# A change to a kernel

A Trainium2 kernel in raw Bass. Each change is traced through the code before it is run; then its result is given, and at the end why.

## The inputs

From the reference program:

~~~python
D_MODEL = 1024
BATCH = 1
SEQ = 512
DEPTH = 1
N_META = 16
BLOCK = 128
LEAD = BLOCK
FOX_HD = 64
FOX_HEADS = D_MODEL // FOX_HD
FOX_W = FOX_HEADS * FOX_HD
RET_HEADS = 4
RET_DK = D_MODEL // (2 * RET_HEADS)
RET_DV = 2 * RET_DK
RET_QK = RET_HEADS * RET_DK
RET_V = RET_HEADS * RET_DV
D_FF = ((8 * D_MODEL // 3 + 127) // 128) * 128
IN_SIZES = (FOX_W, FOX_W, FOX_W, FOX_HEADS, RET_QK, RET_QK, RET_V, RET_V, D_MODEL, D_MODEL)
N_IN = sum(IN_SIZES)
IN_SPLITS = [int(s) for s in np.cumsum(IN_SIZES)[:-1]]
EPS = 1e-6
GN_EPS = 1e-5
ROPE_BASE = 10000.0
FORGET_BIAS_INIT = 3.0
NEG = -1e30
_first_inputs = first_inputs
_narrow_inputs = first_inputs
CHUNK = 64
EPS_2 = 1e-5
N_BRANCH = 2
GMLP_BLOCK = 128
GMLP_WIDTH = 1024
GMLP_GROUPS = 8
GMLP_GDIM = GMLP_WIDTH // GMLP_GROUPS
SSM_INNER = 2 * D_MODEL
SSM_HEAD_DIM = 64
SSM_HEADS = SSM_INNER // SSM_HEAD_DIM
SSM_GROUPS = 4
SSM_HPG = SSM_HEADS // SSM_GROUPS
SSM_STATE = 128
SSM_CONV = 4
SSM_CHUNK = CHUNK
def setup_inputs(seed=0):
    out = dict(first_inputs(seed))
    for name, value in second_inputs(seed + 1).items():
        if name != "x":
            out[name + "_2"] = value
    for name, value in third_inputs(seed + 2).items():
        if name != "x":
            out[name + "_3"] = value
    return out
def setup_inputs(seed=0):
    import zlib
    import numpy as np
    out = dict(_drawn_inputs(seed))
    spreads = {}
    factors = {}
    for name, (base, spread) in spreads.items():
        noise = np.random.default_rng([zlib.crc32(name.encode()), seed]).standard_normal(out[name].shape)
        drawn = base * np.exp(spread * noise) if base else spread * noise
        out[name] = jnp.asarray(drawn.astype(out[name].dtype))
    for name, factor in factors.items():
        out[name] = (out[name] * factor).astype(out[name].dtype)
    return out
~~~

## The kernel

This version passes the check below. Parts that the changes do not touch are left out, as marked.

~~~python
from contextlib import ExitStack
import numpy as np
import concourse.bass as bass
from concourse import mybir
F32 = mybir.dt.float32
ALU = mybir.AluOpType
ACT = mybir.ActivationFunctionType
AX = mybir.AxisListType
P = 128
T = 512
META = 16
TM = T + META
HALF = TM // 2
NT = T // P
D = 1024
# ... lines 16 to 55 left out
    def wait(self, n=None):
# ... lines 57 to 63 left out
        self.first = stream.slots_planned
        self.loads = list(stream.loads)
        self.groups = slots // ksplit
# ... lines 67 to 100 left out
        self.used = ctx.enter_context(nc.semaphore("weight_slots_used"))
        self.loads = [0] * WEIGHT_SLOTS
        self.slots_planned = 0
        self.plans = []
        self.at = 0
# ... lines 106 to 114 left out
class Kernel:
    def __init__(self, nc, ctx):
        self.nc, self.ctx = nc, ctx
        self.sems = Semaphores(nc, ctx, 146)
        self.own_act, self.own_dve, self.own_pool = (Own(ctx.enter_context(nc.semaphore(f"own_{name}"))) for name in ("act", "dve", "pool"))
        self.stream = WeightStream(nc, ctx)
        self.ps = ctx.enter_context(nc.psum_tensor("psum", [P, 8 * T], F32))
        self.ident, self.ones, self.head_ones, self.causal = (self.sb(ctx, name, P) for name in ("identity", "ones", "head_ones", "causal_mask"))
        self.vectors = self.sb(ctx, "vector_columns", VECTOR_ROWS)
        self.eps = {value: self.sb(ctx, f"eps_{i}", 1) for i, value in enumerate((1e-6, 1e-5))}
# ... lines 125 to 129 left out
    def bank(self, b, width=T, rows=P, at=0):
        return self.ps[0:rows, b * T + at:b * T + at + width]
    def wide(self, b, width, rows=P):
        return self.bank(b, rows=rows) if width == T else self.ps[0:rows, b * T:(b + 2) * T].rearrange("p (h n) -> p h n", n=T)[:, :, 0:HALF]
# ... lines 134 to 138 left out
    def __init__(self, K, X, U, gain, eps, made, width=T, bank=6):
        self.K, self.X, self.U, self.gain, self.eps, self.made, self.width, self.first_bank = K, X, U, gain, eps, made, width, bank
# ... lines 141 to 146 left out
        self.unscaled, self.squared, self.added, self.summed, self.rooted = take(KD), take(KD), take(KD - 1), take(1), take(1)
# ... lines 148 to 166 left out
        act.activation(self.u(c), self.x(c), ACT.Copy, scale=self.gain(c)).then_inc(self.unscaled.h, 1)
# ... lines 168 to 187 left out
        K, own = self.K, self.K.own_act.of(act)
        r = self.r() if self.width == T else split(self.r())
        act.wait_ge(*self.summed(1))
        own(act.activation(r, K.wide(self.first_bank, self.width), ACT.Ln, scale=1.0 / D, bias=K.eps[self.eps][:, :]))
        own.wait()
        act.activation(r, r, ACT.Exp, scale=-0.5).then_inc(self.rooted.h, 1)
class ScaledNorm(TileNorm):
# ... lines 195 to 198 left out
        self.squared, self.added, self.summed, self.rooted, self.scaled = take(KD), take(KD - 3), take(1), take(1), take(KD)
# ... lines 200 to 206 left out
        act.activation(self.u(c), self.x(c), ACT.Copy, scale=self.gain(c)).then_inc(self.unscaled.h, 1)
# ... lines 208 to 218 left out
    def scale_dve(self, dve, done):
        dve.wait_ge(*self.rooted(1))
        self.scale_tiles_dve(dve, self.r(), done)
# ... lines 222 to 227 left out
class DoubleNorm(ScaledNorm):
# ... lines 229 to 236 left out
        self.squared, self.added, self.summed, self.rooted, self.scaled = take(KD), take(KD - 3), take(2), take(3), take(KD)
# ... lines 238 to 243 left out
        K = self.K
# ... lines 245 to 251 left out
        act.activation(self.second_square(c), self.x(c), ACT.Square, scale=self.gain(c)).then_inc(self.squared.h, 1)
        if c == 0:
            act.wait_ge(*self.gained(1))
        act.activation(self.u(c), self.x(c), ACT.Copy, scale=self.K.gains[:, c:c + 1]).then_inc(self.unscaled.h, 1)
# ... lines 256 to 275 left out
        K, own, r, second = self.K, self.K.own_act.of(act), self.first_r, self.second_r
        act.wait_ge(*self.summed(1))
        own(act.activation(r, K.bank(6), ACT.Ln, scale=1.0 / D, bias=K.eps[self.eps][:, :]))
        own.wait()
        act.activation(second, r, ACT.Exp, scale=-1.0).then_inc(self.rooted.h, 1)
        act.wait_ge(*self.rooted(1))
        act.activation(r, r, ACT.Exp, scale=-0.5).then_inc(self.rooted.h, 1)
        act.wait_ge(*self.weighed(1))
        own(act.activation(second, second, ACT.Ln, scale=1.0 / D, bias=K.eps[self.second_eps][:, :]))
        own.wait()
        act.activation(second, second, ACT.Exp, scale=-0.5).then_inc(self.rooted.h, 1)
    def scale_dve(self, dve, done):
        K, own, first, second = self.K, self.K.own_dve.of(dve), self.first_r, self.second_r
        dve.wait_ge(*self.rooted(1))
        dve.wait_ge(*self.summed(2))
        dve.tensor_tensor(second, second, K.bank(7), ALU.mult).then_inc(self.weighed.h, 1)
        dve.wait_ge(*self.rooted(3))
        own(dve.tensor_tensor(second, second, first, ALU.mult))
        own.wait()
        self.scale_tiles_dve(dve, second, done)
# ... lines 296 to 298 left out
class FeedForward:
    BANK = {1: 6, 2: 0, 6: 1, 3: 2, 4: 3, 5: 4, 7: 5}
    UP_ORDER, DOWN_ORDER = (1, 2, 3, 6, 5, 7, 4), (1, 2, 6, 5, 7, 3, 4)
    def __init__(self, K, X, U, up, down, norm, width=T, conv=None, out=None):
        self.K, self.X, self.U, self.up, self.down, self.norm, self.width, self.conv, self.out = K, X, U, up, down, norm, width, conv, out
        self.next = self.follower = self.tables = None
# ... lines 305 to 311 left out
        self.made = take(KD)
# ... lines 313 to 316 left out
    def work(self, at, width=None):
        return self.K.work[:, at:at + (self.H if width is None else width)]
    def hidden(self, a, part=None):
        at = a * self.width
# ... lines 321 to 332 left out
        at = self.BANK[m] * T
# ... lines 334 to 339 left out
    def sync(self, sp):
        K = self.K
# ... lines 342 to 345 left out
        if self.out is not None:
            written = K.sems.take(16 * KD)
            for j in range(KD):
                sp.wait_ge(*self.made(j + 1))
# ... lines 350 to 357 left out
    def sums_pool(self, pool, plan, k):
        K, own = self.K, self.K.own_pool.of(pool)
        n, pairs = self.weights_of(plan, k)
        at = plan.slot_of(k) * SLOT
        a = K.stream.ring[:, at:at + pairs * 4 * P].rearrange("p (q j i n) -> p q j i n", j=2, i=2, n=P)
        a11, a12, a21, a22 = (a[:, :, j, i, :] for i in range(2) for j in range(2))
        s1, s2, s4 = (by(self.work(self.sum_at(n, i), pairs * P), P) for i in range(3))
        plan.wait_full(pool, k)
        if n > 1:
            pool.wait_ge(K.stream.used, self.up.first + n)
        own(pool.tensor_tensor(s1, a21, a22, ALU.add))
        own.wait()
        own(pool.tensor_tensor(s2, s1, a11, ALU.subtract))
        pool.tensor_tensor(a21, a11, a21, ALU.subtract)
        own.wait()
        pool.tensor_tensor(s4, a12, s2, ALU.subtract).then_inc(self.weight_sums.h, 1)
    def hidden_sums_pool(self, pool, p):
        own = self.K.own_pool.of(pool)
# ... lines 376 to 397 left out
    def first_pe(self, pe):
        K, norm, up = self.K, self.norm, self.up
        up.wait_full(pe, 0)
        if self.width == T:
            pe.wait_ge(*norm.made(6))
# ... lines 403 to 416 left out
    def strassen_pe(self, pe, plan, k, j, order, right):
        K, up = self.K, plan is self.up
        n, pairs = self.weights_of(plan, k)
        first, last_part = k % plan.ksplit == 0, k % plan.ksplit == plan.ksplit - 1
# ... lines 421 to 428 left out
        summed = False
        for m in order:
            if first:
                self.bank_free_pe(pe, j, m)
            if m > 2 and not summed:
                summed = True
# ... lines 435 to 441 left out
    def bank_free_pe(self, pe, j, m):
# ... lines 443 to 452 left out
        else:
            pe.wait_ge(*(self.made(2 * pairs) if pairs > 0 else self.read_all(j)))
# ... lines 455 to 538 left out
        K, norm = self.K, self.norm
# ... lines 540 to 561 left out
    def three_dve(self, dve, j, at):
        dve.wait_ge(*self.copied(j + 1))
        dve.wait_ge(*self.three(j + 1))
        dve.tensor_tensor(self.temps(at, self.u_at(2)), self.twice(self.m1()), self.banks(2, 6), ALU.add)\
           .then_inc(self.read_three.h, 1)
    def five_dve(self, dve, j, at):
        own = self.K.own_dve.of(dve)
# ... lines 569 to 583 left out
        K, own = self.K, self.K.own_dve.of(dve)
# ... lines 585 to 592 left out
        before = [own(dve.tensor_scalar(acc[ct], raw[ct], weight[ct][0], vector(K, name_b)(channel[ct]), ALU.mult, ALU.add))
                  for ct in range(2)]
# ... lines 595 to 608 left out
    def down_dve(self, dve, j, c):
        own, at, up = self.K.own_dve.of(dve), 2 * c * TM, self.up.groups
# ... lines 611 to 613 left out
        dve.wait_ge(*(self.products(up) if c == 0 else self.made(2 * c)))
# ... lines 615 to 622 left out
        self.add_half(dve, other_tokens, self.banks(3, 4)).then_inc(self.made.h, 2)
# ... lines 624 to 629 left out
        at = self.top
# ... lines 631 to 633 left out
    def __call__(self, at, width, rows=slice(0, P)):
        return self.buf[rows, at:at + width]
    def blocks(self, at, count, stride, width, rows=slice(0, P)):
# ... lines 637 to 640 left out
    def two(self, first, second, count, stride, width, rows=slice(0, P)):
# ... lines 642 to 650 left out
class Halves:
# ... lines 652 to 655 left out
        at = self.start + c * self.stride + part * self.H
        return self.buf[:, at:at + self.H]
    def tiles(self, p, count, j, part):
        return bass.AP(self.buf, self.start + (2 * p + j) * self.stride + part * self.H, [[self.pitch, P], [2 * self.stride, count], [1, self.H]])
    def sum(self, i, p, count=1):
        at = self.sums(i, p)
# ... lines 662 to 678 left out
class Sevens:
# ... lines 680 to 682 left out
    def __init__(self, K, plans, banks, sums_at, parts_at, made=None):
        self.K, self.banks, self.sums_at, self.parts_at, self.made = K, banks, sums_at, parts_at, made
# ... lines 685 to 701 left out
    def bank(self, x):
        return by(self.K.bank(self.banks[x]), self.H)
    def half_bank(self, m):
# ... lines 705 to 715 stand in the diff
        a = K.stream.ring[:, at:at + pairs * 4 * P].rearrange("p (q j i n) -> p q j i n", j=2, i=2, n=P)
        a11, a12, a21, a22 = (a[:, :, j, i, :] for i in range(2) for j in range(2))
        s1, s2, s4 = (by(K.work[:, self.weight_sum(n, i):self.weight_sum(n, i) + pairs * P], P) for i in range(3))
        plan.wait_full(pool, k)
        if n > 1:
            pool.wait_ge(*self.passed(n - 2))
        own(pool.tensor_tensor(s1, a21, a22, ALU.add))
        own.wait()
# ... lines 724 to 729 stand in the diff
            at = self.weight_sum(n, {5: 0, 6: 1, 3: 2}[m]) + p * P
            return self.K.work[:, at:at + P]
        i, kt = {1: (0, 0), 2: (0, 1), 4: (1, 1), 7: (1, 0)}[m]
        return plan.slot(k % WEIGHT_SLOTS)[:, 2 * p + kt, i * P:(i + 1) * P]
    def job_pe(self, pe, j, source, ready):
        K = self.K
        plan, c = self.jobs[j]
        for part in range(plan.ksplit):
            k = c * plan.ksplit + part
            n, pairs = self.slot(plan, k), plan.kt // 2
            first, last_part = part == 0, part == plan.ksplit - 1
            plan.wait_full(pe, k)
            for m in self.ORDER:
                if first and j:
                    self.bank_free_pe(pe, j, m)
                if m == 6:
                    pe.wait_ge(*self.weight_sums(n + 1))
                for p in range(pairs):
                    ready(pe, m, part * pairs + p)
                    last = pe.matmul(self.half_bank(m), self.left(plan, k, n, m, p), source.right(m, part * pairs + p),
                                     start=first and p == 0 and m in (1, 2, 5, 3), stop=last_part and p == pairs - 1, skip_group_check=True)
                    if p == pairs - 1 and last_part and m in (1, 6, 7):
                        last.then_inc({1: self.one, 6: self.three, 7: self.five}[m].h, 1)
                    if p == pairs - 1 and m == 4:
                        last.then_inc(K.stream.used, 1)
                    yield
    def bank_free_pe(self, pe, j, m):
# ... lines 757 to 762 left out
        elif m == 3:
            pe.wait_ge(*(self.read_all(j) if j <= self.results else self.made(2 * (j - self.results))))
# ... lines 765 to 772 left out
    def three_dve(self, dve, j, c11):
        dve.wait_ge(*self.copied(j + 1))
        dve.wait_ge(*self.three(j + 1))
        dve.tensor_tensor(self.two(c11, self.parts_at + self.H), self.twice(self.part(0)), self.bank(1), ALU.add)\
           .then_inc(self.read_three.h, 1)
    def five_dve(self, dve, j, c22):
        own = self.K.own_dve.of(dve)
# ... lines 780 to 789 left out
    def residual_dve(self, dve, j, X, tile, at):
        own, first, H = self.K.own_dve.of(dve), tile * TM, self.H
# ... lines 792 to 801 left out
        dve.tensor_tensor(other_half, other_half, self.bank(3), ALU.add).then_inc(self.made.h, 2)
# ... lines 803 to 807 left out
RET_DV = 256
PAIR_UNITS = 2 * NT
# ... lines 810 to 813 left out
class FirstMixer:
    def __init__(self, K, d, tables, X, U, plans, scratch, norm):
        self.K, self.d, self.tables, self.X, self.U, self.plans, self.scratch, self.norm = K, d, tables, X, U, plans, scratch, norm
# ... lines 817 to 819 left out
        self.made = self.s["added"]
    def places(self):
        A = self.A = Arena(self.K.work, WORK)
# ... lines 823 to 825 left out
        self.ga = A.put(KD * T)
# ... lines 827 to 833 left out
        self.meta_min, self.total = A.put(2 * PAIR_UNITS), A.put(2 * PAIR_UNITS)
        self.ngain, self.eps, self.b = A.put(1), A.put(1), A.put(1)
# ... lines 836 to 842 left out
        self.R, self.yn = self.pt, self.ncb
# ... lines 844 to 846 left out
    def take_signals(self):
        K = self.K
        self.s = {name: K.sems.take(n) for name, n in dict(
# ... lines 850 to 856 left out
            side=28, side_read_a=28, side_read_b=28, roped=8, ga_open=8,
            k_turned=4, k_scaled=4, ret_scored=4, decayed=4, qx_ready=4, states=4, stated=4, ret_out=4, deviated=4, rooted_ret=4,
            normed=4, y_back=4, gated=4, out_first=8, merged=8, weighed_b=8, added=8).items()}
    def early_sync(self, sp):
        A, S, tb = self.A, self.s, self.tables
        for k in range(3):
            self.plans["fox_q"].send(sp, k)
        sp.wait_ge(*self.norm.made(KD))
        sp.dma_start(A(self.b, 1, slice(0, FOX_HEADS)), self.d["b_forget"][0].rearrange("(h a) -> h a", a=1)).then_inc(S["loaded"].h, 16)
        for at, name, width in ((self.cos, "rope_cos", TM), (self.sin, "rope_sin", TM), (self.own_block, "own_block", T)):
            sp.dma_start(A(at, width), tb[name]).then_inc(S["loaded"].h, 16)
    def sync(self, sp):
        A, S, tb = self.A, self.s, self.tables
# ... lines 870 to 885 left out
        stream, plans = self.K.stream, self.plans
# ... lines 887 to 904 left out
        S = self.s
# ... lines 906 to 911 left out
    def gpsimd(self, pool):
        A, S, U = self.A, self.s, self.U
        pool.wait_ge(*self.norm.made(KD))
# ... lines 915 to 919 left out
        pool.tensor_copy(A(self.um, D).rearrange("p (k u m) -> p k u m", k=KD, u=PAIR_UNITS), meta).then_inc(S["turned_meta"].h, 1)
# ... lines 921 to 934 left out
    def tensor(self, pe):
        S = self.s
# ... lines 937 to 946 left out
        side = self.early_side_pe(pe)
        self.spent = 0
        self.attention_pe(pe, side)
        for _ in side:
# ... lines 951 to 1020 left out
    def square_sum_pe(self, pe, n):
# ... lines 1022 to 1032 left out
        last.then_inc(S["summed"].h, 1)
# ... lines 1034 to 1103 left out
    def scores_pe(self, pe, s):
        K, A, S = self.K, self.A, self.s
        p, _, i = self.units()[s]
# ... lines 1107 to 1155 left out
    def side_until(self, side, until):
        while self.spent < until:
            weight = next(side, None)
            if weight is None:
                break
            self.spent += weight
# ... lines 1162 to 1239 left out
    def retention_pe(self, pe):
        K, A, S = self.K, self.A, self.s
        side = self.late_side_pe(pe)
# ... lines 1243 to 1308 left out
    def scalar(self, act):
# ... lines 1310 to 1314 left out
        for n in range(2 * KD + 1):
            if n < 2 * KD:
                act.wait_ge(*self.qk_done(n))
                if n > 1:
                    act.wait_ge(*S["summed"](n - 1))
                square = self.square(n) if n < KD else split(self.square(n))
                act.activation(square, self.qk_banks(n), ACT.Square).then_inc(S["squared"].h, 1)
            if n:
                m = n - 1
                act.wait_ge(*S["summed"](m + 1))
# ... lines 1325 to 1330 left out
            if n == 2:
# ... lines 1332 to 1334 left out
                act.activation(A(self.fa, TM, H), A(self.fa, TM, H), ACT.Ln, bias=1.0).then_inc(S["logs"].h, 1)
# ... lines 1336 to 1408 left out
    def retention_act(self, act):
# ... lines 1410 to 1412 left out
        for h in range(RET_HEADS):
# ... lines 1414 to 1420 left out
            if h == 0:
                for c in range(KD):
                    ga = A(self.ga + c * T, T)
                    act.activation(ga, ga, ACT.Sigmoid, bias=V("b_gate")(c)).then_inc(S["ga_open"].h, 1)
# ... lines 1425 to 1503 left out
    def attention_dve(self, dve, own):
# ... lines 1505 to 1511 left out
        for s in range(n + 8):
            p, rel = s // PAIR_UNITS, s % PAIR_UNITS
            if s < n:
                _, h, i = units[s]
# ... lines 1516 to 1561 left out
    def total_dve(self, dve, own, p):
        A, S = self.A, self.s
        total = A(self.total + (p % 2) * PAIR_UNITS, PAIR_UNITS)
# ... lines 1565 to 1572 left out
    def tail_dve(self, dve, p):
        A, S = self.A, self.s
        dve.wait_ge(*S["weighed_all"](p + 1))
        dve.tensor_tensor(by(A(self.q + p * T, T), 64), by(self.pair_bank(p), 64),
                          spread(A(self.total + (p % 2) * PAIR_UNITS, PAIR_UNITS), 64), ALU.mult).then_inc(S["tails"].h, 1)
# ... lines 1578 to 1592 left out
    def retention_dve(self, dve, own):
# ... lines 1594 to 1597 left out
        R = [A(self.R + c * RET_DV, RET_DV) for c in range(NT)]
        for h in range(RET_HEADS):
# ... lines 1600 to 1606 left out
            for c in range(1, NT):
# ... lines 1608 to 1612 left out
                else:
                    step.then_inc(S["stated"].h, 1)
# ... lines 1615 to 1646 left out
    def late_side_dve(self, dve, ends, slot):
        K, A, S = self.K, self.A, self.s
        for end, name, c in ends:
# ... lines 1650 to 1652 left out
            ga = A(self.ga + c * T, T)
            dve.wait_ge(*self.side_done(name, c))
            dve.wait_ge(*S["ga_open"](c + 1))
            dve.tensor_tensor(ga, ga, K.bank(self.side_bank(place)), ALU.mult).then_inc(*self.side_read(place))
    def outputs_dve(self, dve, own):
# ... lines 1658 to 1672 left out
        self.next.last_add_dve(dve)
    def out_done(self, name, c):
        plan = self.plans[name]
        return plan.done(c // 2) if c % 2 else self.s["out_first"]((4 if name == "w_out1" else 0) + c // 2 + 1)
GMLP_GROUPS = 8
# ... lines 1678 to 1685 stand in the diff
    def __init__(self, K, d, tables, X, U, plans, sums, norm):
        self.K, self.d, self.tables, self.X, self.U, self.plans, self.line, self.norm = K, d, tables, X, U, plans, sums, norm
        self.V = lambda name: vector(K, name)
        self.tiles = [(name, c) for name, n in self.ORDER for c in range(n)]
        self.first = {name: self.tiles.index((name, 0)) for name, _ in self.ORDER}
# ... lines 1691 to 1697 stand in the diff
        self.u_side = Halves(U, KD * TM, 0, TM, work, at(self.u_sums))
        self.a_side = Halves(work, WORK, self.gu, T, work, at(self.gain))
        self.b_side = Halves(work, WORK, self.xs, T, work, self.b_sums)
        self.out_side = Halves(work, WORK, self.ga, T, work, at(self.u_sums))
# ... lines 1702 to 1704 left out
    def places(self):
        A = self.A = Arena(self.K.work, WORK)
        self.xs, self.bt, self.cbm = A.put(16 * T), A.put(8 * T), A.put(4 * T)
        self.ct = self.bt + 4 * T
        self.gu, self.gv, self.u_sums = A.put(KD * T), A.put(NT * D), A.put(KD * T)
        self.ab, self.seg = A.put(4 * T), A.put(4 * T)
        self.xd, self.xe = A.put(T), A.put(T)
        self.skip, self.skip_heads, self.small, self.eps, self.mask = A.put(SSM_PAIRS), A.put(SSM_HEADS), A.put(4), A.put(1), A.put(P)
        self.R = A.put(3 * P)
        self.acum_n, self.dt_n, self.end_n, self.dk = (A.put(NT * SSM_HEADS) for _ in range(4))
# ... lines 1715 to 1721 stand in the diff
        self.zs, self.sq, self.gacc = self.seg, self.ab, self.ab + 2 * T
        self.r = (self.xd, self.xe)
        self.ga, self.gb = self.gv, self.gu
    def take_signals(self):
        K = self.K
        self.s = {name: K.sems.take(n) for name, n in dict(
# ... lines 1728 to 1731 left out
            turned_w=1, w_ready=1, measured=1, rooted_v=1, normed=8, mixed=8, biased=8, gated=8,
            z_open=8, opened=16, squares=16, added=12, gsummed=4, groot=4, scaled=16, a_open=8, b_open=8, merged=4, made=8,
            u_summed=2, a_summed=1, b_summed=4, out_summed=4).items()}
    def early_sync(self, sp):
        A, S, tb, d = self.A, self.s, self.tables, self.d
        sp.wait_ge(*self.norm.made(KD))
# ... lines 1738 to 1741 left out
        sp.dma_start(A(self.mask, P), tb["causal01"]).then_inc(S["loaded"].h, 16)
        sp.dma_start(A(self.skip_heads, SSM_HEADS), d["ssm_d_2"][0].partition_broadcast(P)).then_inc(S["loaded"].h, 16)
    def sync(self, sp):
# ... lines 1745 to 1753 left out
        sp.dma_start(by(A(self.w_rows, GMLP_GROUPS * P), P), d["gmlp_ws_2"][0].rearrange("g t s -> t g s")).then_inc(S["w_loaded"].h, 16)
# ... lines 1755 to 1762 left out
        sp.wait_ge(*S["out"](SSM_PAIRS))
# ... lines 1764 to 1787 left out
    def was_read(self, place):
        return self.s[f"read{place % 3}"](place // 3 + 1)
    def free(self, pe, place):
        if place > 2:
            pe.wait_ge(*self.was_read(place - 3))
    def tile_pe(self, pe, place):
# ... lines 1794 to 1810 left out
        for kt in range(KD):
# ... lines 1812 to 1817 left out
            yield 2
    def whole_tiles_pe(self, pe, name):
        first = self.first[name]
        for place in range(first, first + dict(self.ORDER)[name]):
            for _ in self.tile_pe(pe, place):
                pass
            yield place - first
# ... lines 1825 to 1841 stand in the diff
        K, S = self.K, self.s
        self.norm.early_sum_pe(pe)
# ... lines 1844 to 1855 left out
        xs = self.first["xs"]
        for g in range(SSM_GROUPS):
            if g % 2 == 0:
                for _ in self.tile_pe(pe, xs + g // 2):
                    pass
            self.group_pe(pe, g)
        self.spent = 0
# ... lines 1863 to 1890 stand in the diff
            if m == 1:
                pe.wait_ge(*S["gated"](2 * p + 2))
# ... lines 1893 to 1932 left out
    def turn_pe(self, pe, j):
        K, A, S = self.K, self.A, self.s
        pe.wait_ge(*S["ready"](8 + j + 1))
        if j:
            pe.wait_ge(*S["carried"](j))
# ... lines 1938 to 1943 left out
    def states_pe(self, pe, j):
        K, A, S = self.K, self.A, self.s
        pe.wait_ge(*S["carried"](j + 1))
        if j:
            pe.wait_ge(*S["stated"](j))
# ... lines 1949 to 1951 left out
    def outputs_pe(self, pe, j):
        K, A, S = self.K, self.A, self.s
        pe.wait_ge(*S["stated"](j + 1))
        pe.wait_ge(*S["aged"](j + 1))
        pe.wait_ge(*S["weighted"](j + 1))
        if j > 1:
            pe.wait_ge(*S["summed"](j - 1))
        seg, ce = self.seg + (j % 2) * 2 * T, self.ab + (j % 2) * 2 * T
        for c in range(NT):
# ... lines 1961 to 1963 left out
            if c:
                for h in range(2):
                    o = K.bank(5 + j % 2)[64 * h:64 * h + 64, c * P:(c + 1) * P]
                    last = pe.matmul(o, A(self.R + (c - 1) * P + 64 * h, 64), A(ce + h * T + c * P, P), start=False, stop=True)
        last.then_inc(S["out"].h, 1)
# ... lines 1969 to 1975 stand in the diff
    def spatial_pe(self, pe, g):
        K, A, S = self.K, self.A, self.s
        pe.wait_ge(*S["normed"](g + 1))
        if g > 1:
            pe.wait_ge(*S["biased"](g - 1))
        for t in range(NT):
            last = pe.matmul(K.bank(3 + g % 2, P, P, t * P), A(self.vn + (g % 2) * T + t * P, P), A(self.w_t + g * P, P), start=True, stop=True)
        last.then_inc(S["mixed"].h, 1)
    def group_sum_pe(self, pe, g):
        K, A, S = self.K, self.A, self.s
# ... lines 1986 to 1992 stand in the diff
        pool.memset(A(self.eps, 1), 1e-5).then_inc(S["cleared"].h, 1)
        own, D = self.K.own_pool.of(pool), self.dense
        pool.wait_ge(*self.norm.scaled(KD))
        pool.wait_ge(*S["by_token"](1))
        self.u_side.first_sums(pool, own, 0, KD // 2).then_inc(S["u_summed"].h, 1)
# ... lines 1998 to 2016 stand in the diff
            g = n - self.first_slot["gate_b2"] - 1
            if 0 <= g < SSM_GROUPS:
                pool.wait_ge(*self.plans["w_proj_a"].done(3))
# ... lines 2020 to 2041 left out
    def weight_pool(self, pool, j):
# ... lines 2043 to 2047 left out
        pool.tensor_tensor(seg, seg, same(A(self.cbm + (j // 4) * T, T), 2), ALU.mult).then_inc(S["weighted"].h, 1)
    def scalar(self, act):
# ... lines 2050 to 2059 left out
        act.activation(dt, dt, ACT.Ln, bias=1.0).then_inc(S["logs"].h, 1)
# ... lines 2061 to 2064 left out
        for g in range(SSM_GROUPS):
# ... lines 2066 to 2068 left out
            act.activation(A(self.bt + g * T, T), K.bank(self.group_banks(g)[0]), ACT.Copy).then_inc(S["copied"].h, 1)
        self.decays_act(act, 0)
        ends = self.slot_ends()
        for slot in range(3 * SSM_PAIRS):
            j = slot // 3
            for place in ends.get(slot, []):
                if self.tiles[place][0] == "xs":
# ... lines 2076 to 2078 left out
            if slot % 3 == 1 and j + 1 < SSM_PAIRS:
                self.decays_act(act, j + 1)
        act.wait_ge(*S["cleared"](1))
# ... lines 2082 to 2096 stand in the diff
                self.open_act(act, j)
            else:
                self.gate_act(act, j, self.ga, 0, "a_open")
        for j in range(12, 16):
            D.one_act(act, j)
        for j in range(16, 20):
            D.one_act(act, j)
# ... lines 2104 to 2114 left out
    def gate_act(self, act, j, at, bias, name):
        plan, c = self.dense.jobs[j]
        act.wait_ge(*self.dense.read_all(j + 1))
        for t in (2 * c, 2 * c + 1):
            gate = self.A(at + t * T, T)
            act.activation(gate, gate, ACT.Sigmoid, bias=self.V("gate_bias_2")(bias + t)).then_inc(self.s[name].h, 1)
# ... lines 2121 to 2129 left out
    def silu_act(self, act, place):
        at = self.A(self.conv_at(place), T)
        act.wait_ge(*self.was_read(place))
# ... lines 2133 to 2149 left out
    def result(self, j):
        return self.zs + (j % 2) * 2 * T
    def open_act(self, act, j):
        z = self.A(self.result(j), 2 * T)
        act.wait_ge(*self.dense.read_all(j + 1))
        act.activation(z, z, ACT.Silu).then_inc(self.s["z_open"].h, 1)
    def square_act(self, act, t):
        A, S = self.A, self.s
        g = t // 4
        act.wait_ge(*S["opened"](t + 1))
        if t % 4 == 0:
            if g > 1:
                act.wait_ge(*S["gsummed"](g - 1))
            out = A(self.gacc + (g % 2) * T, T)
        else:
            if t > 2:
                act.wait_ge(*S["added"](self.adds_until(t - 2)))
            out = A(self.sq + (t % 2) * T, T)
        act.activation(out, A(self.xs + t * T, T), ACT.Square).then_inc(S["squares"].h, 1)
    def adds_until(self, t):
        return 3 * (t // 4) + t % 4
    def group_root_act(self, act, own, g):
        K, A, S = self.K, self.A, self.s
        r = A(self.r[g % 2], T)
# ... lines 2174 to 2180 stand in the diff
        K, A, S, V = self.K, self.A, self.s, self.V
        own = K.own_dve.of(dve)
        self.norm.scale_dve(dve, self.plans["dt"].done(0))
# ... lines 2184 to 2204 left out
        for slot in range(3 * SSM_PAIRS):
# ... lines 2206 to 2212 left out
            for place in ends.get(slot, []):
                if self.tiles[place][0] == "xs":
                    self.convolve_dve(dve, own, place)
            if slot % 3 == 2:
                x = A(self.xs + j * T, T)
# ... lines 2218 to 2240 stand in the diff
            ga = A(self.ga + c * 2 * T, 2 * T)
            dve.wait_ge(*S["a_open"](2 * c + 2))
            dve.wait_ge(*self.dense.read_all(j + 1))
            own(dve.tensor_tensor(ga, ga, A(self.result(j), 2 * T), ALU.mult))
        for j in range(16, 20):
            self.evict_dve(dve, j, self.gb + (j - 16) * 2 * T)
        dve.wait_ge(*self.plans["gate_b2"].done(3))
        for j in range(20, 24):
            self.evict_dve(dve, j, self.result(j))
            c = j - 20
            ga, gb = A(self.ga + c * 2 * T, 2 * T), A(self.gb + c * 2 * T, 2 * T)
            dve.wait_ge(*S["b_open"](2 * c + 2))
            dve.wait_ge(*self.dense.read_all(j + 1))
            own(dve.tensor_tensor(gb, gb, A(self.result(j), 2 * T), ALU.mult))
            own.wait()
            dve.tensor_tensor(ga, ga, gb, ALU.add).then_inc(S["merged"].h, 1)
# ... lines 2257 to 2266 left out
    def five_all_dve(self, dve, j, at, between=lambda: None):
        H = HALF_BANK
        self.dense.five_dve(dve, j, at + 3 * H)
        between()
        self.dense.all_dve(dve, j, at + H, at + 2 * H)
    def evict_dve(self, dve, j, at):
        self.dense.three_dve(dve, j, at)
        self.five_all_dve(dve, j, at)
    def open_dve(self, dve, j):
        if not 0 <= j < 8:
            return
        A, S = self.A, self.s
        if j == 0:
            dve.wait_ge(*S["summed"](SSM_PAIRS))
        dve.wait_ge(*S["z_open"](j + 1))
        for t in (2 * j, 2 * j + 1):
            y = A(self.xs + t * T, T)
            dve.tensor_tensor(y, y, A(self.result(j) + (t % 2) * T, T), ALU.mult).then_inc(S["opened"].h, 1)
# ... lines 2285 to 2308 left out
    def by_token_dve(self, dve, own):
# ... lines 2310 to 2316 left out
        dve.tensor_tensor(A(self.end_n, n), K.bank(5, n, P, 2 * n), A(self.acum_n, n), ALU.subtract).then_inc(S["by_token"].h, 1)
# ... lines 2318 to 2331 left out
    def factors_dve(self, dve, j):
# ... lines 2333 to 2342 left out
        last.then_inc(S["carried"].h, 1)
    def state_dve(self, dve, own, j):
# ... lines 2345 to 2356 left out
        last.then_inc(S["stated"].h, 1)
# ... lines 2358 to 2362 left out
    def weights_dve(self, dve, own):
        K, A, S = self.K, self.A, self.s
        dve.wait_ge(*S["turned_w"](1))
        for b in range(2):
            last = dve.tensor_copy(A(self.w_t + b * T, T), K.bank(3 + b))
        own(last)
        own.wait()
        dve.memset(by(A(self.w_t, GMLP_GROUPS * P, half(1)), P)[:, :, 0:64], 0.0).then_inc(S["w_ready"].h, 1)
    def measure_dve(self, dve, own):
        A, S = self.A, self.s
        n = NT * GMLP_GROUPS
        dve.wait_ge(*self.was_read(len(self.tiles) - 1))
        dve.wait_ge(*S["weighted"](SSM_PAIRS))
        for i in range(n):
            last = dve.bn_stats(A(self.stats + 6 * i, 6), A(self.gv + i * P, P))
        own(last)
        own.wait()
        for i in range(n):
            last = dve.bn_aggr(A(self.mv + 2 * i, 2), A(self.stats + 6 * i, 6))
        own(last)
        own.wait()
        dve.tensor_copy(A(self.rstd, n), A(self.mv, 2 * n)[:, 1:2 * n:2]).then_inc(S["measured"].h, 1)
    def every_block(self, at, g):
        return same(self.A(at + g * P, P), NT)
    def normalize_dve(self, dve, own, g):
        A, S = self.A, self.s
        vn = by(A(self.vn + (g % 2) * T, T), P)
        if g == 0:
            dve.wait_ge(*S["rooted_v"](1))
            dve.wait_ge(*S["spatial_loaded"](16 * 3))
            dve.wait_ge(*S["w_ready"](1))
        if g > 1:
            dve.wait_ge(*S["mixed"](g - 1))
        for t in range(NT):
            n = g + t * GMLP_GROUPS
            last = dve.tensor_scalar(A(self.vn + (g % 2) * T + t * P, P), A(self.gv + t * D + g * P, P), A(self.mv + 2 * n, 1),
                                     A(self.rstd + n, 1), ALU.subtract, ALU.mult)
        own(last)
        own.wait()
        own(dve.tensor_tensor(vn, vn, self.every_block(self.gain, g), ALU.mult))
        own.wait()
        dve.tensor_tensor(vn, vn, self.every_block(self.bias, g), ALU.add).then_inc(S["normed"].h, 1)
    def gate_dve(self, dve, own, g):
        K, A, S = self.K, self.A, self.s
        dve.wait_ge(*S["mixed"](g + 1))
        if g:
            dve.wait_ge(*S["gated"](g))
        dve.tensor_tensor(by(A(self.mix, T), P), by(K.bank(3 + g % 2), P), self.every_block(self.token_bias, g), ALU.add)\
           .then_inc(S["biased"].h, 1)
        dve.wait_ge(*S["biased"](g + 1))
        gu = A(self.gu + g * T, T)
        dve.tensor_tensor(gu, gu, A(self.mix, T), ALU.mult).then_inc(S["gated"].h, 1)
    def scale_dve(self, dve, j):
        if j not in (4, 6, 8, 10):
            return
        g = (j - 4) // 2
        A, S = self.A, self.s
        dve.wait_ge(*S["groot"](g + 1))
        for t in range(4 * g, 4 * g + 4):
            y = A(self.xs + t * T, T)
            dve.scalar_tensor_tensor(out=y, in0=y, scalar=self.V("ssm_norm_w_2")(t), in1=A(self.r[g % 2], T), op0=ALU.mult, op1=ALU.mult)\
               .then_inc(S["scaled"].h, 1)
NSA_HEADS = 8
NSA_GROUPS = 2
CMP_BLOCK = 32
CMP_STRIDE = 16
# ... lines 2429 to 2431 left out
BIAS_W = T
# ... lines 2433 to 2445 left out
class ThirdMixer:
# ... lines 2447 to 2506 left out
    def take_scan_signals(self):
# ... lines 2508 to 2515 left out
        self.made = K.sems.take(KD)
    def early_sync(self, sp):
        A, S, d, tb = self.A, self.s, self.d, self.tables
        sp.wait_ge(*self.norm.made(KD))
# ... lines 2520 to 2533 left out
    def sync(self, sp):
# ... lines 2535 to 2537 left out
        for p in range(0, P, LINES):
            shifted = bass.AP(self.scratch.tensor, P - 1 - p, [[2 * T - 1, LINES], [2 * T * LINES, NSA_HEADS], [1, BIAS_W]])
            sp.dma_start(by(A(self.bias, NSA_HEADS * BIAS_W, slice(p, p + LINES)), BIAS_W), shifted).then_inc(S["bias_landed"].h, 16)
# ... lines 2541 to 2549 left out
    def gpsimd(self, pool):
        A, S = self.A, self.s
        pool.wait_ge(*self.norm.made(KD))
# ... lines 2553 to 2748 left out
    def attention_pe(self, pe):
# ... lines 2750 to 2756 left out
        for s in range(n + 3):
            if s < n:
                i, _, j, g, br = units[s]
# ... lines 2760 to 2771 left out
            if s >= 3:
                u = s - 3
                i, _, j, g, br = units[u]
# ... lines 2775 to 3101 left out
    def attention_dve(self, dve, own):
# ... lines 3103 to 3107 left out
        for s in range(n + 3):
            if s < n:
                i, _, j, g, br = units[s]
# ... lines 3111 to 3124 left out
    def compressed_scores_dve(self, dve, own, x):
# ... lines 3126 to 3130 left out
        bias = by(A(self.bias, NSA_HEADS * BIAS_W), BIAS_W)[:, :, first:first + CMP_STRIDE * (seen - 1) + 1:CMP_STRIDE]
# ... lines 3132 to 3141 left out
    def compressed_tail_dve(self, dve, own, x):
        K, A, S = self.K, self.A, self.s
        i = x
        total, scale = A(self.cmp_stat + 8, 8), A(self.cmp_stat + 16, 8)
# ... lines 3146 to 3155 left out
    def tail_dve(self, dve, own, group):
        K, A, S = self.K, self.A, self.s
        i, jj, _, _, _ = self.units()[group * 8]
# ... lines 3159 to 3566 left out
    def scan_dve(self, dve):
# ... lines 3568 to 3570 left out
        def mask(i, n=1):
# ... lines 3572 to 3731 left out
def three_blocks_kernel(nc, d, tables, columns, scratch, sums, out):
    with ExitStack() as ctx:
# ... lines 3734 to 3762 left out
        def _(sp):
# ... lines 3764 to 3772 left out
        def _(pool):
# ... lines 3774 to 3785 left out
        def _(pe):
# ... lines 3787 to 3795 left out
        def _(act):
# ... lines 3797 to 3810 left out
        def _(dve):
# ... lines 3812 to 3885 left out
~~~

## The check

Each version is built for the chip and then run in the instruction-level simulator with its race detector on. The run must end, and the outputs must be finite and agree with the reference within bounds. A version can fail by a data race, a semaphore race, a deadlock, NaN or inf, wrong values, a read of memory that it has not written, or a refusal by the build. The simulator fills memory that was never written with NaN and refuses most reads of bytes that still belong to an earlier tile.

## Change 1, to the kernel above

~~~diff
--- before.py
+++ after.py
@@ -705,11 +705,11 @@
         x, i = self.PLACE[m]
         return self.K.bank(self.banks[x], self.H, P, i * self.H)
     def weight_sum(self, n, i):
-        return self.sums_at[n % 2] + i * 4 * P
+        return self.sums_at[n % 2][i]
     def passed(self, n):
         plan, k = self.slots[n]
         return self.K.stream.used, plan.first + k + 1
-    def sums_pool(self, pool, n):
+    def sums_pool(self, pool, n, before_last=lambda: None):
         K, own = self.K, self.K.own_pool.of(pool)
         plan, k = self.slots[n]
         at, pairs = plan.slot_of(k) * SLOT, plan.kt // 2
@@ -724,6 +724,7 @@
         own(pool.tensor_tensor(s2, s1, a11, ALU.subtract))
         pool.tensor_tensor(a21, a11, a21, ALU.subtract)
         own.wait()
+        before_last()
         pool.tensor_tensor(s4, a12, s2, ALU.subtract).then_inc(self.weight_sums.h, 1)
     def left(self, plan, k, n, m, p):
         if m in (3, 5, 6):
@@ -1678,8 +1679,8 @@
 SSM_HEADS = 32
 SSM_GROUPS = 4
 SSM_PAIRS = SSM_HEADS // 2
-SHARE = 11
 TILE = 16
+JOB = 28
 class SecondMixer:
     ORDER = (("bc", 8), ("xs", 16), ("gmlp_u", 8), ("gmlp_v", 8))
     DENSE = ("ssm_z", "gate_a2", "w_proj_a", "gate_b2", "w_proj_b", "w_out2")
@@ -1691,7 +1692,7 @@
         self.places()
         self.take_signals()
         self.made = self.s["made"]
-        self.dense = Sevens(K, [plans[name] for name in self.DENSE], (0, 1, 2, 5), self.weight_sums_at, self.u_sums + 6 * T, self.made)
+        self.dense = Sevens(K, [plans[name] for name in self.DENSE], (0, 1, 2, 7), self.weight_sums_at, self.u_sums + 6 * T, self.made)
         self.first_job = {name: self.dense.job(plans[name]) for name in self.DENSE}
         self.first_slot = {name: self.dense.slot(plans[name], 0) for name in self.DENSE}
         work, at = K.work, lambda start: lambda i, p: start + i * 2 * T + p * HALF_BANK
@@ -1715,7 +1716,7 @@
         self.w_rows, self.w_t = A.put(GMLP_GROUPS * P), A.put(GMLP_GROUPS * P)
         self.stats = A.put(9 * NT * GMLP_GROUPS)
         self.tz, self.tm, self.dt, self.starts, self.acum, self.ends = (self.gv + i * T for i in range(6))
-        self.weight_sums_at = self.bt, self.R
+        self.weight_sums_at = (self.bt, self.bt + T, self.bt + 2 * T), (self.mask, self.acum_n, self.w_rows)
         self.gain, self.bias, self.token_bias = (self.bt + 3 * T + i * GMLP_GROUPS * P for i in range(3))
         self.vn, self.mix = self.cbm + T, self.cbm + 3 * T
         self.mv, self.rstd = self.stats + 6 * NT * GMLP_GROUPS, self.stats + 8 * NT * GMLP_GROUPS
@@ -1825,17 +1826,22 @@
     def side_pe(self, pe, start, stop):
         for place in range(start, stop):
             yield from self.tile_pe(pe, place)
+        for _ in self.job_pe(pe, "ssm_z", 0):
+            yield 1
     def side_until(self, side, until):
         while self.spent < until:
             weight = next(side, None)
             if weight is None:
                 break
             self.spent += weight
+    def share(self, slot):
+        total = (len(self.tiles) - self.first["xs"] - 2) * TILE + JOB
+        return -(-(slot + 1) * total // (3 * SSM_PAIRS))
     def slot_ends(self):
         start, stop = self.first["xs"] + 2, len(self.tiles)
         out = {}
         for n, place in enumerate(range(start, stop)):
-            slot = min(-(-(n + 1) * TILE // SHARE) - 1, 3 * SSM_PAIRS - 1)
+            slot = next(at for at in range(3 * SSM_PAIRS) if self.share(at) >= (n + 1) * TILE)
             out.setdefault(slot, []).append(place)
         return out
     def tensor(self, pe):
@@ -1863,28 +1869,33 @@
         side = self.side_pe(pe, xs + 2, len(self.tiles))
         for j in range(SSM_PAIRS):
             self.turn_pe(pe, j)
-            self.side_until(side, (3 * j + 1) * SHARE)
+            self.side_until(side, self.share(3 * j))
             self.states_pe(pe, j)
-            self.side_until(side, (3 * j + 2) * SHARE)
+            self.side_until(side, self.share(3 * j + 1))
             self.outputs_pe(pe, j)
-            self.side_until(side, (3 * j + 3) * SHARE)
+            self.side_until(side, self.share(3 * j + 2))
         for _ in side:
             pass
         self.turn_weights_pe(pe)
         for name in self.DENSE:
-            for c in range(self.plans[name].groups):
-                self.job_pe(pe, name, c)
+            for c in range(name == "ssm_z", self.plans[name].groups):
+                for _ in self.job_pe(pe, name, c):
+                    pass
     def job_pe(self, pe, name, c):
         j = self.first_job[name] + c
         side = {"w_proj_a": self.a_side, "w_proj_b": self.b_side, "w_out2": self.out_side}.get(name, self.u_side)
         for at, _ in enumerate(self.dense.job_pe(pe, j, side, lambda pe, m, p: self.side_ready_pe(pe, name, m, p) if c == 0 else None)):
-            if name == "ssm_z" and 2 <= c < 6 and at in (3, 19):
-                self.spatial_pe(pe, 2 * c - 4 + (at > 3))
+            if 2 <= j < 10 and at == 15:
+                self.spatial_pe(pe, j - 2)
             if j in (3, 5, 7, 9) and at == 11:
                 self.group_sum_pe(pe, (j - 3) // 2)
+            yield
     def side_ready_pe(self, pe, name, m, p):
         S = self.s
         if name == "ssm_z":
+            if m in (1, 2, 5) and p == 0:
+                bank = {1: 0, 2: 1, 5: 2}[m]
+                pe.wait_ge(*self.was_read(max(place for place in range(len(self.tiles)) if place % 3 == bank)))
             if m in (6, 7) and p == 0:
                 pe.wait_ge(*S["u_summed"](1 if m == 6 else 2))
         elif name == "w_proj_a":
@@ -1969,7 +1980,8 @@
     def turn_weights_pe(self, pe):
         K, A, S = self.K, self.A, self.s
         pe.wait_ge(*S["w_loaded"](16))
-        pe.wait_ge(*S["summed"](SSM_PAIRS))
+        pe.wait_ge(*S["carried"](SSM_PAIRS))
+        pe.wait_ge(*S["stated"](SSM_PAIRS))
         for g in range(GMLP_GROUPS):
             last = pe.transpose(K.bank(3 + g // 4, P, P, g % 4 * P), A(self.w_rows + g * P, P), K.ident[:, :])
         last.then_inc(S["turned_w"].h, 1)
@@ -1986,7 +1998,7 @@
         pe.wait_ge(*S["added"](3 * (g + 1)))
         if g:
             pe.wait_ge(*S["groot"](g))
-        pe.matmul(K.bank(7), K.ones[:, :], A(self.gacc + (g % 2) * T, T), start=True, stop=True).then_inc(S["gsummed"].h, 1)
+        pe.matmul(K.bank(5), K.ones[:, :], A(self.gacc + (g % 2) * T, T), start=True, stop=True).then_inc(S["gsummed"].h, 1)
     def gpsimd(self, pool):
         A, S = self.A, self.s
         pool.wait_ge(*self.norm.made(KD))
@@ -1998,19 +2010,19 @@
         for j in range(SSM_PAIRS):
             self.relative_pool(pool, j)
             self.weight_pool(pool, j)
-        pool.wait_ge(*S["out"](12))
-        D.sums_pool(pool, 0)
+            if j == 13:
+                pool.wait_ge(*S["out"](12))
+                D.sums_pool(pool, 0)
         pool.wait_ge(*self.plans["gmlp_v"].done(3))
         self.u_side.last_sum(pool, 0, KD // 2).then_inc(S["u_summed"].h, 1)
         pool.wait_ge(*S["out"](SSM_PAIRS))
-        pool.wait_ge(*S["turned_w"](1))
-        D.sums_pool(pool, 1)
+        D.sums_pool(pool, 1, lambda: pool.wait_ge(*S["turned_w"](1)))
         for n in range(2, len(D.slots)):
             D.sums_pool(pool, n)
             for t in (2 * n - 4, 2 * n - 3):
                 if t < 16 and t % 4:
                     self.add_square_pool(pool, t)
-            if n == self.first_slot["w_proj_a"] - 2:
+            if n == self.first_slot["w_proj_a"] - 1:
                 pool.wait_ge(*S["gated"](GMLP_GROUPS))
                 self.a_side.first_sums(pool, own, 0, KD // 2)
                 self.a_side.last_sum(pool, 0, KD // 2).then_inc(S["a_summed"].h, 1)
@@ -2082,15 +2094,15 @@
         D = self.dense
         for j in range(12):
             D.one_act(act, j)
-            if 0 < j <= 8:
-                self.square_act(act, 2 * j - 2)
-                self.square_act(act, 2 * j - 1)
-            if j == 0:
+            if j == 1:
                 rstd = A(self.rstd, NT * GMLP_GROUPS)
                 act.wait_ge(*S["measured"](1))
                 own(act.activation(rstd, rstd, ACT.Ln, bias=A(self.eps, 1)))
                 own.wait()
                 act.activation(rstd, rstd, ACT.Exp, scale=-0.5).then_inc(S["rooted_v"].h, 1)
+            if 0 < j <= 8:
+                self.square_act(act, 2 * j - 2)
+                self.square_act(act, 2 * j - 1)
             if j in (3, 5, 7, 9):
                 self.group_root_act(act, own, (j - 3) // 2)
             if j < 8:
@@ -2174,7 +2186,7 @@
         act.wait_ge(*S["gsummed"](g + 1))
         if g > 1:
             act.wait_ge(*S["scaled"](4 * (g - 1)))
-        own(act.activation(r, K.bank(7), ACT.Ln, scale=1.0 / (4 * P), bias=A(self.eps, 1)))
+        own(act.activation(r, K.bank(5), ACT.Ln, scale=1.0 / (4 * P), bias=A(self.eps, 1)))
         own.wait()
         act.activation(r, r, ACT.Exp, scale=-0.5).then_inc(S["groot"].h, 1)
     def vector(self, dve):
@@ -2218,23 +2230,19 @@
                 dve.wait_ge(*S["out"](j + 1))
                 dve.scalar_tensor_tensor(out=x, in0=x, scalar=A(self.skip + j, 1), in1=K.bank(5 + j % 2), op0=ALU.mult, op1=ALU.add)\
                    .then_inc(S["summed"].h, 1)
-        self.weights_dve(dve, own)
-        self.measure_dve(dve, own)
-        for j in range(8):
+        for j in range(12):
             self.open_dve(dve, j - 1)
             self.scale_dve(dve, j)
-            if 1 <= j <= 4:
-                self.normalize_dve(dve, own, 2 * j - 2)
-            self.dense.three_dve(dve, j, self.result(j))
-            if 1 <= j <= 4:
-                self.normalize_dve(dve, own, 2 * j - 1)
-            if 2 <= j <= 5:
-                self.gate_dve(dve, own, 2 * j - 4)
-            self.five_all_dve(dve, j, self.result(j), lambda: self.gate_dve(dve, own, 2 * j - 3) if 2 <= j <= 5 else None)
-        for j in range(8, 12):
-            self.open_dve(dve, j - 1)
-            self.scale_dve(dve, j)
-            self.evict_dve(dve, j, self.ga + (j - 8) * 2 * T)
+            at = self.result(j) if j < 8 else self.ga + (j - 8) * 2 * T
+            if j == 8:
+                self.normalize_dve(dve, own, 7)
+            self.dense.three_dve(dve, j, at)
+            if 2 <= j <= 9:
+                self.gate_dve(dve, own, j - 2)
+            self.five_all_dve(dve, j, at, lambda: self.normalize_dve(dve, own, j - 1) if 1 <= j <= 7 else None)
+            if j == 0:
+                self.weights_dve(dve, own)
+                self.measure_dve(dve, own)
         for j in range(12, 16):
             self.evict_dve(dve, j, self.result(j))
             c = j - 12
~~~

### Trace

1. Hunks in order.
- `weight_sum` returns `self.sums_at[n % 2][i]`; `sums_pool` gains a `before_last` hook ahead of the s4 subtract.
- `SHARE` goes, `JOB = 28` comes. Dense banks (0, 1, 2, 5) become (0, 1, 2, 7).
- Weight sums: even slots `bt`, `bt+T`, `bt+2T`; odd slots `mask`, `acum_n`, `w_rows`.
- `side_pe` appends ssm_z job 0; `share` paces it; `slot_ends` follows.
- `tensor` drops job 0 from the dense loop; `job_pe` becomes a generator; spatial at 15 for j 2..9; bank waits for m 1, 2, 5.
- `turn_weights_pe` waits on `carried` and `stated` instead of `summed`.
- Group sum and root move to bank 5.
- Pool: `sums_pool(0)` inside the pair loop; `turned_w` wait moved to before s4 of slot 1; a_side sums one slot later.
- ScalarE: rstd moves to j == 1, ahead of the squares.
- VectorE: weights and measure after job 0; normalize and gate one per job.

2. Sizes of the weight sums. Each sum is `pairs * P`; the old stride 4*P = 512 = T fixes pairs at 4 or fewer, with kt = 8. Even sums take bt to bt+3T, the old three places, ending before `gain = bt + 3T`. Odd: `mask` = A.put(P) followed by `R` = A.put(3P), together 4P = 512. `acum_n`, `dt_n`, `end_n`, `dk` are four of NT*32 = 128, together 512. `w_rows` is 1024. All fit if `put` is contiguous, as the old three-sum use starting at `R` (1536 words over R, acum_n.., w_rows) also assumed.

3. Who still uses the odd places? s1 (m 5) is written to `mask`+`R`, s2 (m 6) to `acum_n..dk`, s4 (m 3) to `w_rows`. Slot 1 waits `out(SSM_PAIRS)`: PE has finished all outputs, so `R` reads are over. Mask is used by cbm, before the pairs. `acum_n` is read by relative_pool on the pool, `dt_n`, `end_n` and `dk` by factors and state work on VectorE; the out wait follows `stated(16)`, `weighted(16)`, `aged(16)`, so those are done. s4 onto `w_rows` comes after `turned_w`, which counts the PE transposes of `w_rows`. This closes.

4. Even slot 0, at pool iteration j == 13, over bt, bt+T, bt+2T. `bt` holds B for groups 0..3 at bt+g*T, and `ct = bt+4T`. Readers of B of groups 0..2 are pairs 0..11 (j//4). `out(12)` is raised after outputs of pair 11, whose `stated` wait covers states. Does `xd`/turn read bt of group j//4? `states_pe` of pair 12 uses group 3 at bt+3T, not covered. The pool has the wait after relative/weight of 13; weight_pool(13) may itself need PE progress: its waits are in omitted lines. `out(12)` needs `weighted(12)`, already issued by pool at j = 11. No cycle. But does the pool stall at 13 delay pair 14? PE must reach outputs 11, which needs `weighted(12)` from the pool. It closes.

5. Slot 0's fullness: `plan.wait_full(pool, 0)` for ssm_z slot 0. Weight stream slots free in order as earlier plans signal `used`. ssm_z k = 0 may need a ring slot freed by gmlp_v tiles, run as side work. WEIGHT_SLOTS is left out. Pool stuck at j = 13 would withhold `weighted(15)`, and PE would stop at states 14, before outputs 14. What side tiles has PE done by then? total = (40-(8+2))*16+28 = 30*16+28 = 508; xs first is 8, so places 10..39, 30 tiles. share(slot) = ceil((slot+1)*508/48). Before states 14 (slots up to 3*14 = 42): ceil(43*508/48) = ceil(455.08) = 456, 28.5 tiles, so tiles to place 37 done and place 38 begun. Side weights are 2 per kt with KD = 8, giving 16 per tile. So only gmlp_v's last two tiles or so remain; with ssm_z k = 0 directly after it in the stream, the ring need only hold a couple of slots. A tile-to-slot mapping is `done(3)` for gmlp_v's 8 tiles, suggesting 2 tiles per slot; gmlp_v slot 3 holds places 38 and 39. ssm_z slot 0 is the next slot, so a ring of two or more slots is enough. Sending by SyncE may have other waits in its lines, left out.

6. Job 0 as side work: 28 yields = 7 products x 4 pairs, which matches JOB if ksplit is 1. After place 39 at spent 480, job 0 runs from 480 to 508: share(45) = ceil(46*508/48) = 487, share(46) = 498, share(47) = 508. So job 0 starts at slot 45 (share(44) = 477 < 480): after turn_pe(15), before states(15). side_until overshoots by at most one.

What does job 0 wait for there? ORDER is unseen; the start flags name 1, 2, 5, 3 as openers. m 6 needs `weight_sums(1)`, raised by pool at j = 13. m 6, 7 need `u_summed(1 or 2)`. u_summed(2) is `last_sum`, which pool runs after the loop over all 16 pairs and `gmlp_v.done(3)`. The pool loop needs relative_pool(15), weight_pool(15), which run on earlier PE work (by_token, seg slot reuse after `out(14)`-type). PE issued outputs 13 and 14 long before. gmlp_v done(3) is raised by place 39, before job 0. So u_summed(2) is reachable without pair 15's outputs. It closes.

7. Banks during job 0: 0, 1, 2 and 7. Side tiles use place % 3, banks 0..2. Waits: m 1 bank 0 largest place 39, m 2 bank 1 place 37, m 5 bank 2 place 38; `was_read` for each. m 3, 4, 6, 7 share those banks or bank 7 per PLACE. Bank 6? `BANK` for m by PLACE x, two halves each: opened by m 1, 2, 5, 3 with `start`; the fourth opener, m 3, is in bank 7 by elimination. Who uses bank 7 during the pairs? Banks 3, 4 host turned weights; 5 + j%2 host outputs; so turn and states use some of 3, 4, 7. If turn or states used bank 7, job 0's writes there would have to follow their readers. `turn_weights_pe` formerly waited `summed(16)` for banks 3, 4 and now waits `carried(16)` and `stated(16)`: carried follows the factors reading turn's bank, stated follows the reading of states' bank. This is consistent with turn and states in banks 3 and 4, and bank 7 free of them. `by_token_dve` reads bank 5; the group_banks of the cb phase precede. norm sums and the early bank 7 use precede too. The lines for turn_pe's bank are left out, so this does not close on print, but the altered waits fit.

8. Reader waits of place 39: `was_read(39)` = read0(14). Who reads? gmlp_v readers run in slots' `ends`. slot_ends: place 39 is n = 29, needs share >= 480, slot 45 (487). ScalarE/VectorE handle it at slot 45, that is 3*15+0, without need of out(16). Readers at slot 45 on VectorE come around factors of j = 15; state_dve(15) is at slot 46 probably. PE waits for m 1 at slot 45 before states 15. VectorE at slot 45: `carried(16)` then end tile; PE has issued turn 15 and tile 39. No cycle if the slot's work follows. Tile 39 completes at 480 within slot 45's side_until (487), so PE has issued it before. Consistent with the earlier scheme.

9. m 6 wait on `weight_sums(1)` and u_summed within slots 45..47: ScalarE's and VectorE's pair work must not depend on PE's outputs 15 for pool to progress. relative_pool(15) needs seg half 1 free, `out(14)`; issued. Fine. `measure` and dense reads come later, after outputs 15 at slot 47's VectorE step. three_dve(0) needs `three(1)`, in PE order before outputs 15 or after; either way PE is not waiting on it: `bank_free_pe` only for j > 0.

10. one_act(0) writes where? `result(0)` = zs = `seg`, and parts at `u_sums + 6T`. `result(j) = seg + (j%2)*2T`: VectorE three_dve(0) writes seg half 0, read by PE outputs of pair 14; VectorE has passed `out(16)` at slot 47. ScalarE's one_act(0) writes `part(0)` at u_sums+6T..: u_sums is KD*T = 8T; the u sums occupy 3 x 2T = 6T, so parts take 6T..8T. What used u_sums earlier? Only u_side first sums. `zs` placement is safe.

`A(self.sq)`, `gacc` are in `ab`: squares(0) on ScalarE wait `opened`, after VectorE passes out(16). Closes. r = (xd, xe): xd read by outputs, xe by states, done.

11. Bank 5 for group sums: j in 3, 5, 7, 9 at 11. Bank 5 was last read by pair 14's `summed(15)`, and outputs 15 in bank 6. `added(3)` is pool, from squares, from `opened(1..)`, from VectorE after `summed(16)`. Closes. Banks 3, 4 for spatial: `normed(g+1)`, and `w_ready` gating normalize, covers the turned_w read.

12. turn_weights_pe at banks 3, 4: PE's own states 15 and turn 15 waited. Then slot 1's s4 needs `turned_w`, and job 1's m 6 wait on weight_sums(2). Turned_w precedes job 1 on PE. But outputs: `w_t` write by VectorE after job 0's five/all. Closes: w_t is separate from w_rows.

13. stats/measure on VectorE: after job 0's reads; gv as `gmlp_v` values, `was_read(39)`; `weighted(16)`. `ga = gv` overwritten at j = 8: `at = ga + (j-8)*2T`. gv is 4*1024 = 8T; ga + 0..2T is written in job 8, from three_dve(8) on. gv is read in normalize_dve for every g at `gv + t*D + g*P`. normalize(7) stands before three_dve(8), on VectorE itself, but with `own.wait()` after its gv reads. Good: reads of gv are complete before. However ScalarE's one_act(8) writes part at u_sums, not ga. Fine.

14. Per-job normalize: in the between hook of j = 1..7, normalize(j-1): g 0..6; g 7 at j == 8. gate(j-2) for j 2..9 gives g 0..7. PE spatial g = j-2 at job j, at == 15: needs `normed(j-1)`; normalize(j-2) happens in VectorE's job j-1, inside five_all(j-1), after five_dve(j-1). For j = 9, g = 7: normalize(7) at j == 8 start. VectorE job j-1's five needs PE's five(j), in job j-1: issued before job j. Good. spatial also waits `biased(g-1)` = gate(g-2), in VectorE job g = j-2, past. gate(j-2) in VectorE job j waits `mixed(j-1)`, after three_dve(j), which needs `three(j+1)` from PE m 6 end. PE at job j: at 15 then spatial; bank waits of job j need made/read of job j-1: VectorE job j-1 completes before. No cycle.

normalize(g > 1) waits mixed(g-1): g = j-1 at VectorE job j, spatial g-2 = j-3 at PE job j-1. Fine. The vn buffer for g is free then. normalize(7) at j = 8: mixed(6) = spatial 5, PE job 7. Good.

15. ScalarE rstd at j == 1: `measured(1)` comes after VectorE job 0. one_act(1) before it: PE job 1's m 1 bank needs `copied(1)` from one_act(0); no dependence on rooted_v. VectorE normalize(0) at j = 1 in between, after five_dve(1). five_dve(1) needs PE five(2), which needs job 1's bank frees: copied(1), read_three(1), read_five(1) from job 0. Then open_act(1) etc. VectorE open_dve(0) at j = 1 precedes and waits `z_open(1)`: ScalarE open_act(0) at j = 0, after read_all(1). Fine: ScalarE j = 0 loop no longer waits on measured before open_act(0). Square(0), (1) at j == 1 after rstd wait opened(1), (2). Measured precedes open_dve(0) in VectorE order. Good.

open_dve(0) waits summed(16); normalize(0) rooted_v: ScalarE j = 1, needs measured, behind open_act(0) and one_act(1): fine. `cleared(1)` was waited for eps.

16. scale_dve(j) at 4, 6, 8, 10 waits groot(g+1), g = 0 at j = 4: PE gsum at job 3, at 11, needs added(3): pool squares t ≤ 3 for n: t = 2n-4, 2n-3, t 0..3 in n = 2, 3. Pool at n = 3 runs sums_pool(3), waits `passed(1)`. Squares 2, 3 at ScalarE j = 2, needs opened(3), (4): open_dve(1) at VectorE j = 2, needs job 1. Job 3 at 11 on PE: job 2 issued before; chain ends. sums_pool(3) before PE job 3: weight_sums(4), which precede its squares. Job 3 m 6 may precede. Fine. For g = 3: added(12), t up to 15 at n = 9, passes sums_pool(9), PE job 9 at 11: passed(7) only. Squares 14, 15 at ScalarE j = 8: opened(16) from open_dve(7) at VectorE j = 8. Fine.

17. a_side sums: first_slot w_proj_a is 12 by DENSE (ssm_z 8, gate_a2 4); condition n == 11, formerly 10. It waits gated(8), VectorE job 9's gate(7). At n = 11 pool has issued sums 0..11, so PE may run jobs 0..11. passed(9) needed by sums_pool(11). VectorE job 9 needs PE job 9. Good; with n = 10, jobs to 10 would also do. Job 12 m 1 waits gated(2p+2); m needing a_summed waits pool n = 11. Pool then n = 12 later. Fine. a_sums go to `at(self.gain)` = bt+3T, 6T long, over gain, bias, token_bias, to bt+9T = cbm + T (bt is 8T): this touches vn at cbm+T? Sums occupy bt+3T .. bt+9T, i.e. up to cbm+T exclusive; vn starts at cbm+T. Gates read token_bias; gated(8) follows.

18. Spatial bias loads: gain at bt+3T loaded by SyncE after `out(SSM_PAIRS)`; `normalize` waits spatial_loaded(48). bias = gain+2T, token_bias = gain+4T: to bt+9T. Even weight sums end at bt+3T. Disjoint.

19. Semaphore concern: `K.stream.used` is incremented by job 0's m 4 in PE order after gmlp_v's last tile, same order as plans. Increment order matches `plan.first + k + 1`. Pool `passed(n-2)` unchanged. `side_ready_pe` is called for c == 0 at every p; for ssm_z it waits at p == 0 only. The `yield` after spatial does not alter order. `for c in range(name == "ssm_z", ...)` with a bool is legal, range(True, 8) starts at 1. `before_last` default passes; the Halves' `first_sums` unchanged. The closures capture j: `lambda: self.normalize_dve(dve, own, j - 1) if 1 <= j <= 7 else None`, called inside the same iteration. Slot_ends `next(...)` reaches share(47) = 508 >= 480.

20. Weighing. No cycle and no unordered write follows from the printed lines. The riskiest access is job 0's writes to banks 0, 1, 2 and 7 while the pairs still run; banks 0..2 close on `pe.wait_ge(*self.was_read(max(...)))`, while bank 7 rests on left-out turn and state lines that the new waits agree with. Next is slot 0's weight sum over `bt` at j == 13, closed by `pool.wait_ge(*S["out"](12))`. The forecast is a pass, with residual doubt at bank 7 and at the unseen SyncE sends.

Verdict before the run: it passes the check (chance of passing: 71 in 100).

### Result

The version passed the check. It also gave the right result on a Trainium2 chip.

## Why change 1 passed

A near version failed with a data race:

~~~text
PsumBankConflict: PSUM bank conflict (core 0): PE WRITE(psum) and the earlier Activation READ(psum) both use PSUM bank 1, partitions 0-31, and nothing orders them: the earlier instruction is Activation instruction #532 and engine PE is only synchronized with Activation instructions through #531.
Prior Instruction I-16020 : ACT Activation wait:S[weight_slots_used]>=133 out=[dt.float32@work_set+20992:[[35200, 128], [1024, 2], [1, 256]]] in=[dt.float32@psum_set+512:[[4096, 128], [1, 512]], 0, 1, 0] func=ActivationFunctionType.Gelu_apprx_tanh  update:S[stage_signal_10]++1
[cut]
~~~

From that version to this one:

~~~diff
--- before.py
+++ after.py
@@ -710,5 +710,5 @@
         plan, k = self.slots[n]
         return self.K.stream.used, plan.first + k + 1
-    def sums_pool(self, pool, n):
+    def sums_pool(self, pool, n, before_last=lambda: None):
         K, own = self.K, self.K.own_pool.of(pool)
         plan, k = self.slots[n]
@@ -725,4 +725,5 @@
         pool.tensor_tensor(a21, a11, a21, ALU.subtract)
         own.wait()
+        before_last()
         pool.tensor_tensor(s4, a12, s2, ALU.subtract).then_inc(self.weight_sums.h, 1)
     def left(self, plan, k, n, m, p):
@@ -1716,5 +1717,5 @@
         self.stats = A.put(9 * NT * GMLP_GROUPS)
         self.tz, self.tm, self.dt, self.starts, self.acum, self.ends = (self.gv + i * T for i in range(6))
-        self.weight_sums_at = (self.bt, self.bt + T, self.bt + 2 * T), (self.cbm, self.mask, self.acum_n)
+        self.weight_sums_at = (self.bt, self.bt + T, self.bt + 2 * T), (self.mask, self.acum_n, self.w_rows)
         self.gain, self.bias, self.token_bias = (self.bt + 3 * T + i * GMLP_GROUPS * P for i in range(3))
         self.vn, self.mix = self.cbm + T, self.cbm + 3 * T
@@ -1893,4 +1894,7 @@
         S = self.s
         if name == "ssm_z":
+            if m in (1, 2, 5) and p == 0:
+                bank = {1: 0, 2: 1, 5: 2}[m]
+                pe.wait_ge(*self.was_read(max(place for place in range(len(self.tiles)) if place % 3 == bank)))
             if m in (6, 7) and p == 0:
                 pe.wait_ge(*S["u_summed"](1 if m == 6 else 2))
@@ -2013,5 +2017,5 @@
         self.u_side.last_sum(pool, 0, KD // 2).then_inc(S["u_summed"].h, 1)
         pool.wait_ge(*S["out"](SSM_PAIRS))
-        D.sums_pool(pool, 1)
+        D.sums_pool(pool, 1, lambda: pool.wait_ge(*S["turned_w"](1)))
         for n in range(2, len(D.slots)):
             D.sums_pool(pool, n)
~~~

The weakest place is job 0 of `ssm_z`. It now runs as side work right after the last `gmlp_v` tile, and it writes banks 0, 1 and 2, which the tiles use as `place % 3`. The line that keeps it right is `pe.wait_ge(*self.was_read(max(place for place in range(len(self.tiles)) if place % 3 == bank)))`. It waits for place 39, 37 or 38 on bank 0, 1 or 2.

The near version lacks it. The message names the pair: a PE write against Activation #532, a Gelu reading bank 1, with PE synchronized only through #531. The output at 20992 lies 2560 past `gv`, which starts at 18432. That is token blocks 2 and 3, columns 512 to 767, so likely place 37, the last tile on bank 1.

In the kernel before the change job 0 came after `pe.wait_ge(*S["summed"](SSM_PAIRS))`. ScalarE ended its tiles by slot 43, before `self.decays_act(act, j + 1)` for pair 15. That likely ordered the reads through weighting, `out` and `summed`; the middle lines are left out.

The rule comes from the message. The Trainium skill's page "PSUM — Partial Sum Buffer" agrees: two engines on one bank and quadrant at once raise `PSUM_COLLISION`. The other differing hunks, on weight-sum places and the `turned_w` wait, do not explain this message.

The trace in hindsight. The forecast was right. Step 7 decided it, with the `was_read` waits for places 39, 37 and 38; step 20 named the same line. Step 8 is false in "VectorE at slot 45: `carried(16)` then end tile": the VectorE loop acts only `if self.tiles[place][0] == "xs"`, and place 39 is `gmlp_v`. The message shows a ScalarE Gelu reading such a tile. The no-cycle conclusion stands. Step 5 guessed the ring depth and two tiles per slot, step 7 that bank 7 is free of turn and states, step 3 that the mask is read before the pairs. The pass shows that none of these doubts breaks this build, though it does not print the guessed lines. Other numbers, such as 508, 487 and slot 45, recount correctly.

To carry over. When a matmul job is moved up behind tiles that rotate through the same PSUM banks, check that its first write to each bank waits for the reader of that bank's last tile, because a distant wait that used to order them may no longer come first.
